# A change to a kernel

A Trainium2 kernel in raw Bass. Each change is traced through the code before it is run; then its result is given, and at the end why.

## The inputs

From the reference program:

~~~python
D_MODEL = 2048
BATCH = 1
SEQ = 256
DEPTH = 1
HEAD_DIM = 128
GRID_W = 64
Q_BLOCK = 128
A_Q_HEADS = 8
A_KV_HEADS = 2
A_GROUP = A_Q_HEADS // A_KV_HEADS
B_HEADS = 8
WIN_ROWS_MAX = 8
WIN_COLS = 16
A_WIDTH = A_Q_HEADS * HEAD_DIM
B_WIDTH = B_HEADS * HEAD_DIM
MIX_WIDTH = A_WIDTH + B_WIDTH
A_KV_WIDTH = A_KV_HEADS * HEAD_DIM
IN_WIDTH = A_WIDTH + 2 * A_KV_WIDTH + 3 * B_WIDTH
D_FF = 4 * D_MODEL
PLE_DIM = 256
ROPE_THETA = 10000.0
ROPE_AXIS_DIM = HEAD_DIM // 2
NORM_EPS = 1e-6
CTX_LEN = 256
D_CONV = D_MODEL // 2
CONV_WIDTH = 31
CONV_PAD = (CONV_WIDTH - 1) // 2
D_HGRN = D_MODEL // 2
HGRN_HEAD_DIM = 128
HGRN_HEADS = D_HGRN // HGRN_HEAD_DIM
HGRN_CHUNK = 64
D_FF_2 = 4 * D_MODEL
N_MOD = 6
EPS = 1e-6
D_IN = 5 * D_HGRN + 2 * D_CONV + 2 * D_MODEL
_drawn_inputs = setup_inputs
def setup_inputs(seed=0):
    out = dict(first_inputs(seed))
    for name, value in second_inputs(seed + 1).items():
        if name != "x":
            out[name + "_2"] = value
    return out
def setup_inputs(seed=0):
    import zlib
    import numpy as np
    out = dict(_drawn_inputs(seed))
    spreads = {}
    factors = {'q_norm': 3.73,
     'k_norm': 3.203,
     'pre_ple_norm': 5.635,
     'ctx_2': 8.0,
     'c_ctx_2': 8.0,
     'b_mod_2': 3.637,
     'norm_pre_mix_2': 5.952,
     'norm_post_mix_2': 7.9,
     'norm_pre_mlp_2': 6.643,
     'norm_post_mlp_2': 7.849,
     'conv_dw_b_2': 64.0,
     'conv_ln_g_2': 64.0,
     'conv_ln_b_2': 200.0,
     'hgrn_lb_logits_2': 8.0,
     'hgrn_norm_g_2': 8.0}
    for name, (base, spread) in spreads.items():
        noise = np.random.default_rng([zlib.crc32(name.encode()), seed]).standard_normal(out[name].shape)
        drawn = base * np.exp(spread * noise) if base else spread * noise
        out[name] = __import__('jax').numpy.asarray(drawn.astype(out[name].dtype))
    for name, factor in factors.items():
        out[name] = (out[name] * factor).astype(out[name].dtype)
    return out
~~~

## The kernel

This version passes the check below. Parts that the changes do not touch are left out, as marked.

~~~python
from contextlib import ExitStack
import numpy as np
import concourse.bass as bass
from concourse import mybir
ALU = mybir.AluOpType
ACT = mybir.ActivationFunctionType
F32 = mybir.dt.float32
F32R = mybir.dt.float32r
I8 = mybir.dt.int8
AX_X = mybir.AxisListType.X
P = 128
T = 256
TH = T // P
D = 2048
KT = D // P
NCH = 512
HD = 128
# ... lines 18 to 25 left out
EPS = 1e-6
# ... lines 27 to 30 left out
NSLOT = 4
X_PARTS = [(0, 1), (1, 2), (2, 4), (4, 8)]
N_WARM = 11
NMOD = 6
# ... lines 35 to 38 left out
COL = {}
# ... lines 40 to 45 left out
STACK = 4
# ... lines 47 to 51 left out
MODS = ["normc", "norm3", "norm4"]
NORMS = ["norm0", "norm1", "norm2"] + MODS
POSTS = ["post0", "post1", "post2", "post3", "post4"]
def turned_inputs(a):
    def by_column(name):
        v = np.asarray(a[name], np.float32).reshape(-1)
        if name in ("c_2", "c_ctx_2"):
            return np.repeat(v.reshape(-1, ROWS_OF).T, STACK, axis=0)
        return v.reshape(-1, P).T
    columns = np.concatenate([by_column(name) for name, _ in VECS], 1)
    assert columns.shape == (P, NCOL)
    turned = {"x_turned": a["x"][0].reshape(T, KT, P).transpose(2, 1, 0),
# ... lines 64 to 70 stand in the diff
    t = np.arange(T)
    n = HD // 4
    freq = (np.float32(10000.0) ** (-np.arange(n, dtype=np.float32) / np.float32(n))).astype(np.float32)
# ... lines 74 to 88 left out
    split = []
# ... lines 90 to 102 left out
        for th in range(TH):
# ... lines 104 to 114 left out
def build(nc, I, out):
    ctx = ExitStack()
    with ctx:
# ... lines 118 to 120 left out
        def at(name, shape, dt, offset):
            size = int(np.prod(shape[1:])) * (1 if dt == I8 else 4)
            assert offset + size <= limit, (name, offset + size, limit)
            return nc.alloc_sbuf_tensor_at(name, shape, dt, offset=offset)
# ... lines 125 to 131 left out
        K = 1024
        raw = sb("raw", [P, NSLOT, 2, NCH], F32)
        whi_at = cursor[0]
        whi = sb("whi", [P, NSLOT, 2, NCH], F32R)
        wlo_at = cursor[0]
        wlo = sb("wlo", [P, NSLOT, 2, NCH], F32R)
        xhi_at = cursor[0]
        xhi = sb("xhi", [P, KT, T], F32R)
        xlo_at = cursor[0]
        xlo = sb("xlo", [P, KT, T], F32R)
        hhi_at = cursor[0]
        hhi = sb("hhi", [P, KT, T], F32R)
        hlo_at = cursor[0]
        hlo = sb("hlo", [P, KT, T], F32R)
        res_at = cursor[0]
        res = sb("res", [P, TH, D], F32)
# ... lines 148 to 151 left out
        mcol = sb("mcol", [P, 5, KT], F32)
        modT = sb("modT", [P, NMOD * KT], F32)
# ... lines 154 to 159 left out
        tcol = sb("tcol", [P, 2, 2, T], F32)
        stat = sb("stat", [P, 128], F32)
# ... lines 162 to 169 left out
        xs = at("xs", [P, TH, D], F32, work_at + 16 * K)
        yrow = at("yrow", [P, TH, D], F32, work_at)
        gbc = at("gbc", [P, D], F32, work_at + 32 * K)
        rrow = at("rrow", [P, TH, NCH], F32, work_at + 32 * K)
        sqrow = at("sqrow", [P, TH, NCH], F32, work_at + 36 * K)
        erow = at("erow", [P, TH, D], F32, work_at + 16 * K)
        trow = at("trow", [P, TH, D], F32, work_at + 16 * K)
        tjunk = at("tjunk", [P, D], F32, work_at + 32 * K)
        cjunk = at("cjunk", [P, D], F32, hhi_at)
        gbc1 = at("gbc1", [P, D], F32, hlo_at)
        gbc2 = at("gbc2", [P, D], F32, work_at)
        y3row = at("y3row", [P, TH, NCH], F32, xhi_at)
# ... lines 182 to 190 stand in the diff
        pturned = at("pturned", [P, PLE // P, T], F32, work_at + 56 * K)
        xturned = at("xturned", [P, KT, T], F32, hhi_at)
        xjunk = [at("xjunk0", [P, D], F32, work_at + 4 * K), at("xjunk1", [P, D], F32, work_at + 22 * K)]
        MSLOT = 4
# ... lines 195 to 265 left out
        ps = ctx.enter_context(nc.psum_tensor("ps", [P, 8, NCH], F32))
        TB = [4, 5]
        MB = 6
        landed = [sem(f"landed{i}") for i in range(NSLOT)]
        hi_done = sem("hi_done")
        lo_done = sem("lo_done")
        pe_done = sem("pe_done")
        acc_free = sem("acc_free")
        t_done = sem("t_done")
        t_free = sem("t_free")
        t_hi = sem("t_hi")
        x_lo = sem("x_lo")
# ... lines 278 to 314 left out
        ms_done = sem("ms_done")
        rstd_done = sem("rstd_done")
        mcol_done = sem("mcol_done")
# ... lines 318 to 322 left out
        ht_in = sem("ht_in")
# ... lines 324 to 384 left out
        S = {}
# ... lines 386 to 389 left out
            S["res", k] = sem(f"res_{k}")
# ... lines 391 to 394 left out
            S["sq", k] = sem(f"sq_{k}")
        S["y", "post2"] = sem("y_post2")
        y2_sum = sem("y2_sum")
        yx_sum = sem("yx_sum")
        half_done = sem("half_done")
# ... lines 400 to 408 left out
        SS, SQ = 52, 120
        Y2, YX, X2 = 96, 104, 112
# ... lines 411 to 414 left out
        PART_LOADS = D // (2 * ROWS_OF)
        NSB = DFF // D
        plan = {}
# ... lines 418 to 438 left out
        MODQ, MOD_AT, SUM_AT, RED_AT = [], {}, {}, {}
# ... lines 440 to 465 left out
        def mix_slots(table, first, n, f):
            def run(qs):
                return lambda: [f(q) for q in (qs if isinstance(qs, list) else [qs])]
            at_slot = {8 * c + u: qs for (name, c), row in table.items() if name == "mix" for u, qs in row.items()}
            return {u: run(at_slot[first + u]) for u in range(n) if first + u in at_slot}
        def merge(*extras):
            out = {}
            for e in extras:
                for u, f in e.items():
                    out.setdefault(u, []).append(f)
# ... lines 476 to 481 stand in the diff
        def place(table):
            out = {}
            for a, f in table.items():
                out.setdefault(a // 8, {})[a % 8] = f
            return out
        def slots(table, first, n=8):
            return {s - first: f for s, f in table.items() if first <= s < first + n}
# ... lines 489 to 492 left out
        TG = {}
# ... lines 494 to 500 left out
        def by_blocks(k, i, c):
            return c < 3 and (k == "mlp2" and i != 1)
# ... lines 503 to 529 left out
            def chunk(w, p, col, n=8, s=0, extra=()):
                for u in range(n):
                    load(w[:, u, :, bass.ds(col, NCH)], p + u, s + u)
                    if u in extra:
                        extra[u]()
# ... lines 535 to 610 left out
        def _(act):
            def split(p, s):
                if isinstance(p, int) and p >= n_pieces:
                    return
                act.wait_ge(landed[s % NSLOT], (p - s % NSLOT) * 4 + 16)
                if not (isinstance(p, int) and p < NSLOT):
                    act.wait_ge(pe_done, p - (NSLOT - 1))
                nc.scalar.activation(whi[:, s % NSLOT], raw[:, s % NSLOT], ACT.Copy).then_inc(hi_done, 1)
            def chunk(p, evac=None, n=8, s=0, extra=(), held=0):
                for u in range(n):
                    if u in extra:
                        extra[u]()
                    if u < n - held:
                        split(p + (3 + u), s + 3 + u)
                if evac:
                    act.wait_ge(pe_done, p + n)
                    evac()
# ... lines 628 to 737 left out
            def psum_squares(k, c, g):
                for th in range(TH):
                    ins = nc.scalar.activation(erow[:, th, c * NCH:(c + 1) * NCH], ps[:, bank(g) + th], ACT.Square,
                                               accum_out=stat[:, SS + 4 * th + c:SS + 4 * th + c + 1])
                ins.then_inc(S["sq", k], 1)
# ... lines 743 to 758 left out
            def norm1_square():
                act.wait_ge(S["res", "post0"], 4)
                nc.scalar.activation(yrow[:, 0], res[:, 0], ACT.Square, accum_out=stat[:, 0:1]).then_inc(ss_done, 1)
            def mlp(k, u0, scale, extras):
                p0, g0 = plan[k]
                t0 = TG[k][0]
                for i in range(NSB):
                    for j, (kind, c) in enumerate(SEQ):
                        g = g0 + len(SEQ) * i + j
# ... lines 768 to 773 stand in the diff
                            act.wait_ge(ht_out, 16 * (n + 1))
                            act.wait_ge(t_free, t0 + 8 * i + 2 * c)
                            for g in range(STACK):
                                src = bass.AP(hidden_blocks.tensor, g * TH * STACK * BLK,
                                              [[STACK * TH * STACK * BLK, BLK], [BLK * STACK * TH * STACK * BLK, STACK], [1, TH * STACK * BLK]])
                                act.dma_start(hgather[BLK * g:BLK * (g + 1)].rearrange("p i t k b -> p i (t k b)"), src).then_inc(ht_in, 16)
                        def blocks_high(c, i):
                            n = VIA.index((k, i, c))
                            act.wait_ge(ht_in, 16 * STACK * (n + 1))
                            for th in range(TH):
                                nc.scalar.activation(hhi[:, 4 * c:4 * c + 4, th * P:(th + 1) * P].rearrange("p k (i b) -> p k i b", b=BLK),
                                                     hgather[:, :, th].rearrange("p i k b -> p k i b"), ACT.Copy).then_inc(t_hi, 1)
# ... lines 786 to 791 left out
                        def relu(c=c, i=i, g=g):
                            act.wait_ge(sq_done, i * 8 + (2 * (u0 + c) + 2))
                            if scale and i == 0 and c == 0:
                                act.wait_ge(rstd_done, RMS["norm1"] + 1)
                            for th in range(TH):
                                ins = nc.scalar.activation(rrow[:, th], ps[:, bank(g) + th], ACT.Relu,
                                                           scale=stat[:, 8 + th:9 + th] if scale else 1.0)
                            ins.then_inc(acc_free, 1)
                        evac = relu if kind == "U" else evac_to(yrow, c * NCH, g) if i == 0 else None
# ... lines 801 to 807 stand in the diff
            def context_in():
                act.wait_ge(spill, 16)
                act.dma_start(trow[:], rows_of(I["ctx_2"][0])).then_inc(ctx_in, 16)
            def context_square(th):
                act.wait_ge(ctx_in, 16)
                act.wait_ge(ss_done, 2 * WHOLE["normc"] + th)
                nc.scalar.activation(tjunk[:], trow[:, th], ACT.Square, accum_out=stat[:, th:th + 1]).then_inc(ss_done, 1)
# ... lines 815 to 817 left out
            def mod_high(k, g, dst, gain, shift):
                t0 = TG[k][0]
# ... lines 820 to 824 left out
                for j in range(2):
                    kt = 2 * g + j
                    ins = nc.scalar.activation(tcol[:, g % 2, j], ps[:, TB[(t0 + g) % 2], j * T:(j + 1) * T], ACT.Identity,
                                               scale=gain[:, kt:kt + 1], bias=shift[:, kt:kt + 1])
# ... lines 829 to 1149 left out
            def row_squares(th):
                act.wait_ge(reload, 32)
                act.wait_ge(merged, 4)
                if th:
                    act.wait_ge(S["sq", "norm4"], th)
                nc.scalar.activation(x2junk[:], res[:, th], ACT.Square, accum_out=stat[:, X2 + th:X2 + th + 1]).then_inc(S["sq", "norm4"], 1)
            def scaled_squares(c):
                act.wait_ge(acc_free, g0 + c + 3)
                if c:
                    act.wait_ge(y2_sum, c if c < 3 else 4)
                for th in range(TH):
# ... lines 1161 to 1186 stand in the diff
                    act.wait_ge(S["sq", "post4"], c)
                for th in range(TH):
                    ins = nc.scalar.activation(ojunk[:, th], yrow[:, th, c * NCH:(c + 1) * NCH], ACT.Square,
# ... lines 1190 to 1198 stand in the diff
                act.wait_ge(last_sum, th + 1)
                nc.scalar.activation(ojunk[:, th], yrow[:, th, 3 * NCH:], ACT.Square, accum_out=stat[:, SS + 4 * th + 3:SS + 4 * th + 4])\
                    .then_inc(last_sq, 1)
        @block.tensor
        def _(pe):
            def turn(t, parts):
                if t >= 2:
                    pe.wait_ge(t_free, t - 1)
                for c, src in parts:
                    ins = nc.tensor.transpose(ps[:, TB[t % 2], c:c + P], src, ident)
                ins.then_inc(t_done, 1)
            def norm_turn(k, g, xs=xs):
                turn(TG[k][0] + g, [(j * T + th * P, xs[:, th, (2 * g + j) * P:(2 * g + j + 1) * P])
                                    for j in range(2) for th in range(TH)])
            def chunk(p, g, hi, lo, n=8, s=0, par=None, inserts=None, tokens=None):
                par = g if par is None else par
                pe.wait_ge(acc_free, g + 1)
                for u in range(n):
# ... lines 1217 to 1219 left out
                    def products(m, a, b):
                        for th in range(TH):
                            for k in range(2):
                                kt = 2 * u + k
                                ins = nc.tensor.matmul(ps[:, bank(par) + th], a[:, kt, th * P:(th + 1) * P],
                                                       b[:, (s + u) % NSLOT, k], start=(kt == 0 and m == 0),
                                                       stop=(kt == 2 * n - 1 and m == 2))
                        return ins
                    if high_ready:
                        high_ready()
                    pe.wait_ge(hi_done, p + (u + 1))
                    products(0, hi, whi)
                    if low_ready:
                        low_ready()
# ... lines 1234 to 1240 stand in the diff
                        kt = 2 * u + k
                        ins = nc.tensor.matmul(ps[:, bank(g) + th], a[:, kt, th * P:(th + 1) * P], b[:, u % NSLOT, k],
                                               start=kt == 0 and m == 0, stop=kt == KT - 1 and m == 2)
                    return ins
                for u in range(8 - NSLOT):
                    pe.wait_ge(hi_done, p + u + 1)
                    for th in range(TH):
                        products(u, th, 0, hi, whi)
                    for th in range(TH):
                        products(u, th, 1, lo, whi)
                    pe.wait_ge(lo_done, p + u + 1)
# ... lines 1252 to 1257 stand in the diff
                    pe.wait_ge(lo_done, p + u + 1)
                    ins = products(u, 0, 2, hi, wlo)
                ins.then_inc(half_done, 1)
                for u in range(8 - NSLOT, 8):
                    products(u, 1, 0, hi, whi)
                    products(u, 1, 1, lo, whi)
                    products(u, 1, 2, hi, wlo).then_inc(pe_done, 1)
            def high_of(k, u):
                return lambda: pe.wait_ge(t_hi, TG[k][1] + u + 1)
# ... lines 1267 to 1356 left out
            for c in range(4):
                chunk(p0 + c, g0 + c, hhi, hlo, n=1, s=c,
                      inserts={2: {0: lambda: [turn1(0), turn1(1)]}, 3: {0: lambda: turn1(2)}}.get(c, {}))
# ... lines 1360 to 1363 left out
            def mlp(k, u0, extras, first):
                p0, g0 = plan[k]
                t0 = TG[k][0]
                for i in range(NSB):
                    for j, (kind, c) in enumerate(SEQ):
                        def turn_hidden(c=SEQ[j - 1][1], i=i):
                            pe.wait_ge(sq_done, i * 8 + (2 * (u0 + c) + 4))
                            for h in range(2):
# ... lines 1372 to 1377 left out
                                ins.then_inc(t_done, 1 + (skipped(k, i, c) if c == 3 and h == 0 else 0))
                        def hidden(u, i=i):
                            m = i * 8 + (u // 2 * 2 + 2 if by_blocks(k, i, u // 2) else u + 1)
# ... lines 1381 to 1386 stand in the diff
                        chunk(p0 + 8 * n, g0 + n, *st,
                              inserts=merge(extras.get(n, {}), {3: turn_hidden} if 1 <= j <= 4 and not by_blocks(k, i, j - 1) else {}, sum_inserts(k, n)),
                              tokens=first if n == 0 else {u: hidden(u) for u in range(8)} if kind == "D" and c == 0 else {})
                for f in sum_inserts(k, len(SEQ) * NSB).values():
                    f()
            def context_turn(g):
                pe.wait_ge(S["xn", "normc"], 1)
                pe.wait_ge(S["xm", "normc"], 1)
# ... lines 1395 to 1526 left out
                def parts(hh, d, th):
                    c, c2 = (2 * pair + hh) * HD, (pair % 2 * 2 + hh) * HD
                    return rows5r[:, RF + d, th, c:c + HD], LFR[pair // 2][:, d, th, c2:c2 + HD]
# ... lines 1530 to 1628 left out
            for c in range(4):
                chunk(p0 + 4 * c, g0 + c, hhi[:, HH:KT], hlo[:, HH:KT], n=4,
                      inserts=merge(slots(ho_slots, 4 * c, 4), mix_slots(SUM_AT, 16 + 4 * c, 4, mod_turn)),
                      tokens={} if c else {u: (high_of("o2", u), low_of("o2", u)) for u in range(4)})
            p0, g0 = plan["wo2"]
            def wo_rest(u):
                for g in {2: (6,), 3: (7,)}.get(u, ()):
                    y_turn(g)
# ... lines 1637 to 1656 stand in the diff
            def step(ins):
                steps[0] += 1
                ins.then_inc(dve_step, 1)
                dve.wait_ge(dve_step, steps[0])
            def split(p, s):
                if isinstance(p, int) and p >= n_pieces:
                    return
                dve.wait_ge(hi_done, p + 1)
                nc.vector.tensor_tensor(wlo[:, s % NSLOT], raw[:, s % NSLOT], whi[:, s % NSLOT].bitcast(F32), ALU.subtract)\
                    .then_inc(lo_done, 1)
# ... lines 1667 to 1675 left out
            def plain_low(k, g, gain, hi, lo):
                t0, h0 = TG[k]
                dve.wait_ge(t_hi, h0 + g + 1)
                for j in range(2):
                    kt = 2 * g + j
# ... lines 1681 to 1831 left out
            def chunk_mean_square(k, at):
                dve.wait_ge(S["sq", k], 4)
                step(nc.vector.tensor_reduce(stat[:, 0:2], stat[:, at:at + 8].rearrange("p (h c) -> p h c", c=4), AX_X, ALU.add))
                nc.vector.tensor_scalar(stat[:, 4:6], stat[:, 0:2], 1.0 / D, EPS, ALU.mult, ALU.add).then_inc(ms_done, 1)
# ... lines 1836 to 1846 left out
            def post_res(k, row, c):
                dve.wait_ge(rstd_done, RMS[k] + 1)
                cs = slice(c * NCH, (c + 1) * NCH)
                for th in range(TH):
                    ins = nc.vector.scalar_tensor_tensor(out=res[:, th, cs], in0=row[:, th, cs], scalar=stat[:, 8 + th:9 + th],
                                                         in1=res[:, th, cs], op0=ALU.mult, op1=ALU.add)
                ins.then_inc(S["res", k], 1)
# ... lines 1854 to 1874 left out
            def mlp(k, u0, extras):
                p0, g0 = plan[k]
                t0, h0 = TG[k]
                for i in range(NSB):
                    for j, (kind, c) in enumerate(SEQ):
# ... lines 1880 to 1885 left out
                        def blocks_low(c, i):
                            for th in range(TH):
                                dve.wait_ge(t_hi, i * 8 + (h0 + 2 * c + th + 1))
                                cs = slice(th * P, (th + 1) * P)
                                nc.vector.tensor_tensor(hlo[:, 4 * c:4 * c + 4, cs].rearrange("p k (i b) -> p k i b", b=BLK),
                                                        hgather[:, :, th].rearrange("p i k b -> p k i b"),
                                                        hhi[:, 4 * c:4 * c + 4, cs].rearrange("p k (i b) -> p k i b", b=BLK).bitcast(F32),
                                                        ALU.subtract).then_inc(t_free, 1)
                        def turned(c=SEQ[j - 1][1], i=i):
                            for h in range(2):
                                dve.wait_ge(t_hi, i * 8 + (h0 + 2 * c + h + 1))
                                kt = 4 * c + 2 * h
                                nc.vector.tensor_tensor(hlo[:, kt:kt + 2], ps[:, TB[(t0 + h) % 2]].rearrange("p (a b) -> p a b", a=2),
                                                        hhi[:, kt:kt + 2].bitcast(F32), ALU.subtract).then_inc(t_free, 1)
                        def down(c=c, g=g0 + n):
                            for th in range(TH):
                                y = yrow[:, th, c * NCH:(c + 1) * NCH]
                                ins = nc.vector.tensor_tensor(y, ps[:, bank(g) + th], y, ALU.add)
                            ins.then_inc(acc_free, 1)
# ... lines 1905 to 1911 stand in the diff
                dve.wait_ge(m_red, n_ctx_units)
                nc.vector.tensor_tensor(modT[:, 0:NX], mps[:, 0:NX, 0], bmod[:, 0:NX], ALU.add)
                nc.vector.tensor_tensor(modT1[:], mps[:, 0:NX, 1], bmod[:, 0:NX], ALU.add).then_inc(mod_out, 1)
            def mod_gain(n, part, c, gain):
                nc.vector.scalar_tensor_tensor(out=mcol[:, n], in0=(modT1 if c else modT)[:, part * KT:(part + 1) * KT], scalar=1.0, in1=col(gain),
                                               op0=ALU.add, op1=ALU.mult).then_inc(mcol_done, 1)
# ... lines 1918 to 1941 left out
                nc.vector.tensor_scalar(dst[:, 1], src[:, 1], stat[:, 9:10], None, ALU.mult).then_inc(S["xm", k], 1)
            def mod_low(k, g, hi, lo):
                dve.wait_ge(t_hi, TG[k][1] + g + 1)
                nc.vector.tensor_tensor(lo[:, 2 * g:2 * g + 2], tcol[:, g % 2], hi[:, 2 * g:2 * g + 2].bitcast(F32), ALU.subtract)\
                    .then_inc(x_lo, 1)
# ... lines 1947 to 1975 left out
                nc.vector.tensor_tensor(res[:, :, cs], res[:, :, cs], yrow[:, :, cs], ALU.add).then_inc(S["res", "post1"], 1)
# ... lines 1977 to 2167 left out
            def y_low(g):
                t0, h0 = TG["y"]
# ... lines 2170 to 2188 left out
            def row_mean_square():
                dve.wait_ge(S["sq", "norm4"], TH)
# ... lines 2191 to 2244 stand in the diff
                nc.vector.tensor_tensor(mcol[:, 4], modT[:, NM:], col("norm_post_mlp_2"), ALU.mult).then_inc(mcol_done, 1)
            def post4_gain(c):
                dve.wait_ge(S["sq", "post4"], c + 1)
                dve.wait_ge(gb_out, 32)
                cs = slice(c * NCH, (c + 1) * NCH)
# ... lines 2250 to 2262 stand in the diff
                dve.wait_ge(last_sum, th + 1)
                nc.vector.tensor_tensor(y3row[:, th], y, gbc4[:, cs], ALU.mult).then_inc(S["yg", "post4"], 1)
                dve.wait_ge(S["sq", "post4"], 3)
                dve.wait_ge(last_sq, th + 1)
                step(nc.vector.tensor_reduce(stat[:, th:th + 1], stat[:, SS + 4 * th:SS + 4 * th + 4], AX_X, ALU.add))
                nc.vector.tensor_scalar(stat[:, 4 + th:5 + th], stat[:, th:th + 1], 1.0 / D, EPS, ALU.mult, ALU.add).then_inc(ms_done, 1)
            def last_rows(th):
                dve.wait_ge(rstd_done, RMS["post4"] + 1 + th)
# ... lines 2271 to 2280 left out
        def _(pool):
            half = stat[:, 64:80]
# ... lines 2283 to 2287 left out
            def rstd(k):
                pool.wait_ge(ms_done, RMS[k] + 1)
                nc.gpsimd.tensor_tensor(stat[:, 8:10], stat[:, 4:6], stat[:, 64:66], ALU.pow).then_inc(rstd_done, 1)
# ... lines 2291 to 2349 left out
            nc.gpsimd.tensor_tensor(stat[:, 50:52], stat[:, 48:50], stat[:, 64:66], ALU.pow).then_inc(ln_pow, 1)
            keys(1)
# ... lines 2352 to 2363 stand in the diff
                nc.gpsimd.tensor_tensor(stat[:, 8 + th:9 + th], stat[:, 4 + th:5 + th], half[:, 0:1], ALU.pow).then_inc(rstd_done, 1)
INPUTS = ["x", "p", "pre_mix_norm", "w_in", "q_norm", "k_norm", "rel_pos_bias", "w_o", "post_mix_norm", "pre_mlp_norm",
# ... lines 2366 to 2376 left out
    I = {name: nc.dram_tensor(name, a.shape, mybir.dt.from_np(a.dtype), kind="ExternalInput").ap()
         for name, a in arrays.items()}
# ... lines 2379 to 2382 left out
~~~

## The check

Each version is built for the chip and then run in the instruction-level simulator with its race detector on. The run must end, and the outputs must be finite and agree with the reference within bounds. A version can fail by a data race, a semaphore race, a deadlock, NaN or inf, wrong values, a read of memory that it has not written, or a refusal by the build. The simulator fills memory that was never written with NaN and refuses most reads of bytes that still belong to an earlier tile.

## Change 1, to the kernel above

~~~diff
--- before.py
+++ after.py
@@ -64,7 +64,7 @@
               "p_turned": a["p"][0, 0].reshape(T, PLE // P, P).transpose(2, 1, 0),
               "gain_columns": columns[:, 0:KT], "vector_columns": columns[:, KT:]}
     return {k: np.ascontiguousarray(v) for k, v in turned.items()}
-ROOTS = ["norm0", "post0", "norm1", "normc", "post1", "norm2", "post2", "norm3", "post3", "norm4", "post4"]
+ROOTS = ["norm0", "post0", "norm1", "normc", "post1", "norm2", "post2", "norm3", "post3", "norm4", "post3b", "norm4b", "post4"]
 RMS = {k: n for n, k in enumerate(ROOTS)}
 WHOLE = {k: n for n, k in enumerate(("norm0", "norm1", "normc", "post1", "norm2"))}
 def shape_constants():
@@ -182,9 +182,9 @@
         gbc4 = at("gbc4", [P, D], F32, work_at + 16 * K)
         ojunk = at("ojunk", [P, TH, NCH], F32, work_at + 24 * K)
         sig = at("sig", [P, TH, NCH], F32, tcol_at)
-        yjunk = at("yjunk", [P, TH, NCH], F32, xlo_at)
-        djunk = at("djunk", [P, TH, NCH], F32, xlo_at + 4 * K)
-        x2junk = at("x2junk", [P, D], F32, xlo_at + 8 * K)
+        yjunk = at("yjunk", [P, TH, NCH], F32, xlo_at + 8 * K)
+        djunk = at("djunk", [P, TH, NCH], F32, xlo_at + 12 * K)
+        x2junk = at("x2junk", [P, D], F32, xlo_at)
         rjunk = at("rjunk", [P, TH, NCH], F32, work_at + 44 * K)
         crow = at("crow", [P, TH, D], F32, xhi_at)
         hrow = at("hrow", [P, TH, D], F32, xlo_at)
@@ -476,6 +476,8 @@
             return {u: (lambda fs=fs: [f() for f in fs]) for u, fs in out.items()}
         def bank(g):
             return 2 * (g % 2)
+        HALF_ROWS = [(0, 0), (0, 1), (1, 0), (1, 1), (0, 2), (1, 2), (0, 3), (1, 3)]
+        HALF_OF = {th_c: q for q, th_c in enumerate(HALF_ROWS)}
         EBANK = (4, 0)
         def ctx_group(c):
             return plan["ctx"][1] + c if c < 4 else plan["ctxb"][1] + c - 4
@@ -768,6 +770,8 @@
                         def blocks_out(c=j - 1, i=i):
                             n = VIA.index((k, i, c))
                             act.wait_ge(ht_done, n + 1)
+                            if n:
+                                act.wait_ge(ht_in, 16 * STACK * n)
                             act.dma_start(hidden_blocks, hturned[:].rearrange("p g t k b -> p g (t k b)")).then_inc(ht_out, 16)
                         def blocks_in(c=j - 1, i=i):
                             n = VIA.index((k, i, c))
@@ -801,7 +805,7 @@
                         chunk(p0 + 8 * (len(SEQ) * i + j), evac,
                               extra=merge(extras.get(len(SEQ) * i + j, {}), {} if j < 1 or j > 4 else
                                           {3: blocks_out, 6: blocks_in} if by_blocks(k, i, j - 1) else {TURN_U: turned},
-                                          {1: lambda i=i, j=j: blocks_high(j - 2, i)} if 2 <= j <= 4 and by_blocks(k, i, j - 2) else {}))
+                                          {3: lambda i=i, j=j: blocks_high(j - 2, i)} if 2 <= j <= 4 and by_blocks(k, i, j - 2) else {}))
             def embedding_out():
                 act.wait_ge(acc_free, plan["mlp1"][1] + 2)
                 act.dma_start(e_scratch, erow[:]).then_inc(spill, 16)
@@ -1161,26 +1165,49 @@
                     ins = nc.scalar.activation(yjunk[:, th], yrow[:, th, c * NCH:(c + 1) * NCH], ACT.Square,
                                                accum_out=stat[:, Y2 + 4 * th + c:Y2 + 4 * th + c + 1])
                 ins.then_inc(y2_sum, 1)
-            def last_squares(g):
-                act.wait_ge(y2_sum, 3)
-                for th, (count, done) in enumerate(((0, y2_sum), (7, S["sq", "post3"]))):
-                    if count:
-                        act.wait_ge(yx_sum, count)
-                    nc.scalar.activation(erow[:, th, 3 * NCH:], ps[:, bank(g) + th], ACT.Square,
-                                         accum_out=stat[:, SS + 4 * th + 3:SS + 4 * th + 4]).then_inc(done, 1)
-            def norm4_row(c):
-                act.wait_ge(rstd_done, RMS["norm4"] + 1)
-                act.wait_ge(S["res", "post3"], c + 1)
-                cs = slice(c * NCH, (c + 1) * NCH)
-                nc.scalar.activation(xs[:, 0, cs], res[:, 0, cs], ACT.Copy, scale=stat[:, 10:11]).then_inc(S["xn", "norm4"], 1)
+            last_wo = g0 + 3
+            def half_squares(th):
+                if th:
+                    act.wait_ge(pe_done, plan["mlp2"][0])
+                else:
+                    act.wait_ge(half_done, 1)
+                nc.scalar.activation(erow[:, th, 3 * NCH:], ps[:, bank(last_wo) + th], ACT.Square,
+                                     accum_out=stat[:, SS + 4 * th + 3:SS + 4 * th + 4]).then_inc(S["sq", "post3"], 1)
+            def half_scaled_squares(th):
+                act.wait_ge(yx_sum, 7 + 2 * th)
+                act.wait_ge(y2_sum, 3 + th)
+                ins = nc.scalar.activation(yjunk[:, th], yrow[:, th, 3 * NCH:], ACT.Square, accum_out=stat[:, Y2 + 4 * th + 3:Y2 + 4 * th + 4])
+                ins.then_inc(acc_free if th else y2_sum, 1)
+            def half_high(q):
+                th, c = HALF_ROWS[q]
+                t0 = TG["norm4"][0]
+                if q == 0:
+                    act.wait_ge(mcol_done, 4)
+                act.wait_ge(t_done, t0 + q + 1)
+                if q >= 2:
+                    act.wait_ge(x_lo, 8 * MODS.index("norm4") + q - 1)
+                slot = tcol[:, q % 2].rearrange("p a b -> p (a b)").rearrange("p (k t) -> p k t", t=P)
+                for j in range(4):
+                    kt = 4 * c + j
+                    ins = nc.scalar.activation(slot[:, j], ps[:, TB[(t0 + q) % 2], j * P:(j + 1) * P], ACT.Identity,
+                                               scale=mcol[:, 2, kt:kt + 1], bias=modT[:, 3 * KT + kt:3 * KT + kt + 1])
+                ins.then_inc(t_free, 1)
+                act.wait_ge(t_free, t0 + q + 1)
+                nc.scalar.activation(xhi[:, 4 * c:4 * c + 4, th * P:(th + 1) * P], slot, ACT.Copy).then_inc(t_hi, 1)
             wo_slots = {1: lambda: y_high(4), 2: lambda: y_high(5), 4: lambda: y_high(6), 5: lambda: y_high(7),
                         10: lambda: row_squares(0), 14: lambda: row_squares(1),
                         **{8 * c + 12: (lambda c=c: scaled_squares(c)) for c in range(3)}}
             for c in range(4):
-                chunk(p0 + 8 * c, lambda c=c, g=g0 + c: psum_squares("post3", c, g) if c < 3 else last_squares(g), extra=slots(wo_slots, 8 * c))
-            scaled_squares(3)
-            norm4_row(0)
-            norm4_row(1)
+                chunk(p0 + 8 * c, (lambda c=c, g=g0 + c: psum_squares("post3", c, g)) if c < 3 else None, extra=slots(wo_slots, 8 * c),
+                      held=3 if c == 3 else 0)
+            half_squares(0)
+            half_scaled_squares(0)
+            for u in range(3):
+                split(plan["mlp2"][0] + u, u)
+            half_squares(1)
+            half_high(0)
+            half_scaled_squares(1)
+            half_high(1)
             def post4_squares(c):
                 act.wait_ge(acc_free, plan["mlp2"][1] + len(SEQ) * NSB - 4 + c + 3)
                 if c:
@@ -1190,9 +1217,7 @@
                                                accum_out=stat[:, SS + 4 * th + c:SS + 4 * th + c + 1])
                 ins.then_inc(S["sq", "post4"], 1)
             last = 8 * (len(SEQ) * NSB - 4)
-            high4 = lambda g: mod_high("norm4", g, xhi, mcol[:, 2], modT[:, 3 * KT:4 * KT])
-            mlp("mlp2", 16, False, place({0: lambda: [high4(0), high4(1)], 1: lambda: [norm4_row(2), high4(2)], 2: lambda: [norm4_row(3), high4(3)],
-                                          **{g: (lambda g=g: high4(g + 1)) for g in range(3, 7)},
+            mlp("mlp2", 16, False, place({1: lambda: [half_high(2), half_high(3)], **{q - 2: (lambda q=q: half_high(q)) for q in range(4, 8)},
                                           142: lambda: gate_column_out(1, 5), 150: lambda: gate_row_in(1, gbc4),
                                           **{last + 8 * c + 10: (lambda c=c: post4_squares(c)) for c in range(3)}}))
             for th in range(TH):
@@ -1234,7 +1259,7 @@
                     products(1, lo, whi)
                     pe.wait_ge(lo_done, p + (u + 1))
                     products(2, hi, wlo).then_inc(pe_done, 1)
-            def last_chunk(p, g, hi, lo):
+            def last_chunk(p, g, hi, lo, inserts=None):
                 pe.wait_ge(acc_free, g + 1)
                 def products(u, th, m, a, b):
                     for k in range(2):
@@ -1252,6 +1277,8 @@
                     products(u, 0, 2, hi, wlo)
                     products(u, 1, 2, hi, wlo).then_inc(pe_done, 1)
                 for u in range(8 - NSLOT, 8):
+                    if inserts and u in inserts:
+                        inserts[u]()
                     pe.wait_ge(hi_done, p + u + 1)
                     products(u, 0, 0, hi, whi)
                     products(u, 0, 1, lo, whi)
@@ -1381,6 +1408,9 @@
                             return (lambda: pe.wait_ge(t_hi, TG[k][1] + m)), (lambda: pe.wait_ge(t_free, t0 + m))
                         st = (xhi, xlo) if kind == "U" else (hhi, hlo)
                         n = len(SEQ) * i + j
+                        if k == "mlp2" and n == 0:
+                            first_by_halves(p0, g0, *st)
+                            continue
                         if k == "mlp2" and n == len(SEQ) * NSB - 1:
                             last_chunk(p0 + 8 * n, g0 + n, *st)
                             continue
@@ -1637,20 +1667,51 @@
                 pe.wait_ge(t_free, TG["y"][0] + u + 1)
             chunk(p0, g0, hhi, hlo, inserts=mix_slots(SUM_AT, 32, 8, mod_turn),
                   tokens={u: (high_of("y", u), lambda u=u: wo_rest(u)) for u in range(8)})
-            for c in range(1, 4):
+            for c in (1, 2):
                 chunk(p0 + 8 * c, g0 + c, hhi, hlo, inserts=mix_slots(SUM_AT, 32 + 8 * c, 8, mod_turn))
-            def norm4_turn(g):
-                pe.wait_ge(S["xn", "norm4"], g // 2 + 1)
-                pe.wait_ge(S["xm", "norm4"], g // 2 + 1)
-                norm_turn("norm4", g, xs)
-            norm4_turn(0)
-            norm4_turn(1)
-            def mlp2_rest(u):
-                if u + 2 < 8:
-                    norm4_turn(u + 2)
-                pe.wait_ge(x_lo, 16 + u + 1)
-            mlp("mlp2", 16, {},
-                {u: (high_of("norm4", u), lambda u=u: mlp2_rest(u)) for u in range(8)})
+            last_chunk(p0 + 24, g0 + 3, hhi, hlo, inserts=mix_slots(SUM_AT, 56, 8, mod_turn))
+            assert all(u >= 8 - NSLOT for u in mix_slots(SUM_AT, 56, 8, mod_turn))
+            def half_turn(q):
+                th, c = HALF_ROWS[q]
+                pe.wait_ge(S["xm", "norm4"], q + 1)
+                turn(TG["norm4"][0] + q, [(j * P, xs[:, th, (4 * c + j) * P:(4 * c + j + 1) * P]) for j in range(4)])
+            def first_by_halves(p, g, hi, lo):
+                pe.wait_ge(acc_free, g + 1)
+                def products(u, th, m, a, b):
+                    for k in range(2):
+                        kt = 2 * u + k
+                        ins = nc.tensor.matmul(ps[:, bank(g) + th], a[:, kt, th * P:(th + 1) * P], b[:, u % NSLOT, k],
+                                               start=kt == 0 and m == 0, stop=kt == KT - 1 and m == 2)
+                    return ins
+                def parts(u, halves):
+                    q = max(HALF_OF[th, u // 2] for th in halves)
+                    pe.wait_ge(t_hi, TG["norm4"][1] + q + 1)
+                    pe.wait_ge(hi_done, p + u + 1)
+                    for th in halves:
+                        products(u, th, 0, hi, whi)
+                    pe.wait_ge(x_lo, 8 * MODS.index("norm4") + q + 1)
+                    for th in halves:
+                        products(u, th, 1, lo, whi)
+                    pe.wait_ge(lo_done, p + u + 1)
+                    for th in halves:
+                        ins = products(u, th, 2, hi, wlo)
+                    if 1 in halves:
+                        ins.then_inc(pe_done, 1)
+                half_turn(0)
+                half_turn(1)
+                for u in range(NSLOT):
+                    parts(u, (0,))
+                    if u >= 2:
+                        half_turn(u)
+                for u in range(NSLOT):
+                    parts(u, (1,))
+                    if u != 2:
+                        half_turn({0: 4, 1: 5, 3: 6}[u])
+                for u in range(NSLOT, 8):
+                    parts(u, (0, 1))
+                    if u == NSLOT:
+                        half_turn(7)
+            mlp("mlp2", 16, {}, None)
         @block.vector
         def _(dve):
             steps = [0]
@@ -1905,7 +1966,7 @@
                         chunk(p0 + 8 * n, down if kind == "D" and i and (k == "mlp1" or n < len(SEQ) * NSB - 1) else None,
                               extra=merge(extras.get(n, {}), mod_totals(k, n), mod_extra(k, n, mod_product),
                                           {} if j < 1 or j > 4 else {2: blocks_turned} if by_blocks(k, i, j - 1) else {TURN_U: turned},
-                                          {1: lambda i=i, j=j: blocks_low(j - 2, i)} if 2 <= j <= 4 and by_blocks(k, i, j - 2) else {}))
+                                          {3: lambda i=i, j=j: blocks_low(j - 2, i)} if 2 <= j <= 4 and by_blocks(k, i, j - 2) else {}))
             NM, NP, NX = 5 * KT, 4 * KT, 2 * KT
             bmod = col("b_mod_2", NMOD * KT)
             def mod_of_mixer():
@@ -2191,54 +2252,87 @@
                 nc.vector.tensor_scalar(stat[:, X2 + 2:X2 + 4], stat[:, X2:X2 + 2], 1.0 / D, None, ALU.mult).then_inc(dve_step, 1)
                 steps[0] += 1
             def post3_gain(c):
-                if c < 3:
-                    dve.wait_ge(S["sq", "post3"], c + 1)
+                dve.wait_ge(S["sq", "post3"], c + 1)
                 if c == 0:
                     dve.wait_ge(gb_out, 16)
                     dve.wait_ge(reload, 32)
                     dve.wait_ge(merged, 4)
                 cs = slice(c * NCH, (c + 1) * NCH)
                 b = bank(g0 + c)
-                if c < 3:
-                    nc.vector.tensor_tensor(yrow[:, :, cs], ps[:, b:b + 2], gbc[:, cs].unsqueeze(1).to_broadcast([P, TH, NCH]),
-                                            ALU.mult).then_inc(acc_free, 1)
-                else:
-                    nc.vector.tensor_tensor(yrow[:, 1, cs], ps[:, b + 1], gbc[:, cs], ALU.mult).then_inc(yx_sum, 1)
-                    dve.wait_ge(y2_sum, 4)
-                    nc.vector.tensor_tensor(yrow[:, 0, cs], ps[:, b], gbc[:, cs], ALU.mult).then_inc(acc_free, 1)
-                    chunk_mean_square("post3", SS)
+                nc.vector.tensor_tensor(yrow[:, :, cs], ps[:, b:b + 2], gbc[:, cs].unsqueeze(1).to_broadcast([P, TH, NCH]),
+                                        ALU.mult).then_inc(acc_free, 1)
                 if c:
-                    dve.wait_ge(yx_sum, 2 * c + (c == 3))
+                    dve.wait_ge(yx_sum, 2 * c)
                 dve.wait_ge(acc_free, g0 + c + 3)
                 for th in range(TH):
                     nc.vector.tensor_tensor_reduce(out=djunk[:, th], in0=res[:, th, cs], in1=yrow[:, th, cs], scale=1.0, scalar=0.0,
                                                    op0=ALU.mult, op1=ALU.add,
                                                    accum_out=stat[:, YX + 4 * th + c:YX + 4 * th + c + 1]).then_inc(yx_sum, 1)
-            def norm4_mean_square():
-                r, q, d, a, b = stat[:, 8:10], stat[:, 116:118], stat[:, 118:120], stat[:, 88:90], stat[:, 90:92]
-                dve.wait_ge(yx_sum, 9)
-                dve.wait_ge(y2_sum, 5)
-                step(nc.vector.tensor_reduce(stat[:, 116:120], stat[:, Y2:Y2 + 16].rearrange("p (h c) -> p h c", c=4), AX_X, ALU.add))
-                dve.wait_ge(rstd_done, RMS["post3"] + 1)
+            last_cols = slice(3 * NCH, D)
+            def half_gain(th):
+                if th:
+                    dve.wait_ge(pe_done, plan["mlp2"][0])
+                else:
+                    dve.wait_ge(half_done, 1)
+                dve.wait_ge(S["sq", "post3"], 4 + th)
+                nc.vector.tensor_tensor(yrow[:, th, last_cols], ps[:, bank(g0 + 3) + th], gbc[:, last_cols], ALU.mult).then_inc(yx_sum, 1)
+                step(nc.vector.tensor_reduce(stat[:, th:th + 1], stat[:, SS + 4 * th:SS + 4 * th + 4], AX_X, ALU.add))
+                nc.vector.tensor_scalar(stat[:, 4 + th:5 + th], stat[:, th:th + 1], 1.0 / D, EPS, ALU.mult, ALU.add).then_inc(ms_done, 1)
+            def half_dot(th):
+                dve.wait_ge(yx_sum, 7 + 2 * th)
+                nc.vector.tensor_tensor_reduce(out=djunk[:, th], in0=res[:, th, last_cols], in1=yrow[:, th, last_cols], scale=1.0, scalar=0.0,
+                                               op0=ALU.mult, op1=ALU.add,
+                                               accum_out=stat[:, YX + 4 * th + 3:YX + 4 * th + 4]).then_inc(yx_sum, 1)
+            def half_mean_square(th):
+                r, q, d, a, b = (stat[:, n + th:n + th + 1] for n in (8, 116, 118, 88, 90))
+                dve.wait_ge(yx_sum, 8 + 2 * th)
+                if th:
+                    dve.wait_ge(acc_free, g0 + 6)
+                else:
+                    dve.wait_ge(y2_sum, 4)
+                step(nc.vector.tensor_reduce(q, stat[:, Y2 + 4 * th:Y2 + 4 * th + 4], AX_X, ALU.add))
+                step(nc.vector.tensor_reduce(d, stat[:, YX + 4 * th:YX + 4 * th + 4], AX_X, ALU.add))
+                dve.wait_ge(rstd_done, RMS["post3b" if th else "post3"] + 1)
                 step(nc.vector.tensor_tensor(a, q, r, ALU.mult))
                 step(nc.vector.scalar_tensor_tensor(out=b, in0=d, scalar=2.0, in1=a, op0=ALU.mult, op1=ALU.add))
                 step(nc.vector.scalar_tensor_tensor(out=a, in0=b, scalar=1.0 / D, in1=r, op0=ALU.mult, op1=ALU.mult))
-                step(nc.vector.tensor_tensor(b, a, stat[:, X2 + 2:X2 + 4], ALU.add))
-                nc.vector.tensor_scalar(stat[:, 4:6], b, 0.0, EPS, ALU.max, ALU.add).then_inc(ms_done, 1)
-            def norm4_row(c):
-                post_res("post3", yrow, c)
-                dve.wait_ge(rstd_done, RMS["norm4"] + 1)
-                dve.wait_ge(S["res", "post3"], c + 1)
+                step(nc.vector.tensor_tensor(b, a, stat[:, X2 + 2 + th:X2 + 3 + th], ALU.add))
+                nc.vector.tensor_scalar(stat[:, 4 + th:5 + th], b, 0.0, EPS, ALU.max, ALU.add).then_inc(ms_done, 1)
+            def half_row(q):
+                th, c = HALF_ROWS[q]
                 cs = slice(c * NCH, (c + 1) * NCH)
-                nc.vector.tensor_scalar(xs[:, 1, cs], res[:, 1, cs], stat[:, 11:12], None, ALU.mult).then_inc(S["xm", "norm4"], 1)
+                nc.vector.scalar_tensor_tensor(out=res[:, th, cs], in0=yrow[:, th, cs], scalar=stat[:, 8 + th:9 + th],
+                                               in1=res[:, th, cs], op0=ALU.mult, op1=ALU.add).then_inc(S["res", "post3"], 1)
+                dve.wait_ge(rstd_done, RMS["norm4b" if th else "norm4"] + 1)
+                dve.wait_ge(S["res", "post3"], q + 1)
+                nc.vector.tensor_scalar(xs[:, th, cs], res[:, th, cs], stat[:, 10 + th:11 + th], None, ALU.mult).then_inc(S["xm", "norm4"], 1)
+            def half_low(q):
+                th, c = HALF_ROWS[q]
+                dve.wait_ge(t_hi, TG["norm4"][1] + q + 1)
+                ks = slice(4 * c, 4 * c + 4)
+                slot = tcol[:, q % 2].rearrange("p a b -> p (a b)").rearrange("p (k t) -> p k t", t=P)
+                nc.vector.tensor_tensor(xlo[:, ks, th * P:(th + 1) * P], slot, xhi[:, ks, th * P:(th + 1) * P].bitcast(F32), ALU.subtract)\
+                    .then_inc(x_lo, 1)
             wo_slots = {1: lambda: y_low(4), 2: lambda: y_low(5), 4: lambda: y_low(6), 5: lambda: y_low(7), 20: row_mean_square, 31: norm4_gain}
             for c in range(4):
-                chunk(p0 + 8 * c, lambda c=c: post3_gain(c), extra=merge(slots(wo_slots, 8 * c), mix_slots(RED_AT, 32 + 8 * c, 8, mod_total),
+                chunk(p0 + 8 * c, (lambda c=c: post3_gain(c)) if c < 3 else None, held=3 if c == 3 else 0, extra=merge(slots(wo_slots, 8 * c), mix_slots(RED_AT, 32 + 8 * c, 8, mod_total),
                                                                                              mix_slots(MOD_AT, 32 + 8 * c, 8, mod_product)))
-            norm4_mean_square()
-            norm4_row(0)
-            norm4_row(1)
-            low4 = lambda g: mod_low("norm4", g, xhi, xlo)
+            m0 = plan["mlp2"][0]
+            half_gain(0)
+            half_dot(0)
+            half_mean_square(0)
+            half_row(0)
+            half_row(1)
+            split(m0, 0)
+            half_gain(1)
+            half_dot(1)
+            half_low(0)
+            half_mean_square(1)
+            split(m0 + 1, 1)
+            half_low(1)
+            half_row(2)
+            half_row(3)
+            split(m0 + 2, 2)
             def last_mods():
                 dve.wait_ge(m_red, len(UNITS))
                 step(nc.vector.tensor_tensor(modT[:, NM:], mps[:, NM:, 0], bmod[:, NM:], ALU.add))
@@ -2250,13 +2344,13 @@
                 nc.vector.tensor_tensor(yrow[:, :, cs], yrow[:, :, cs], gbc4[:, cs].unsqueeze(1).to_broadcast([P, TH, NCH]), ALU.mult)\
                     .then_inc(S["yg", "post4"], 1)
             last = 8 * (len(SEQ) * NSB - 4)
-            mlp("mlp2", 16, place({0: lambda: [low4(0), norm4_row(2)], 1: lambda: [low4(1), norm4_row(3)],
-                               **{g: (lambda g=g: low4(g)) for g in range(2, 8)}, 137: last_mods, **{last + 8 * c + 13: (lambda c=c: post4_gain(c)) for c in range(3)}}))
+            mlp("mlp2", 16, place({0: lambda: half_row(4), 1: lambda: [half_low(2), half_row(5), half_low(3)], 2: lambda: [half_row(6), half_low(4)],
+                               3: lambda: [half_row(7), half_low(5)], 4: lambda: half_low(6), 5: lambda: half_low(7), 137: last_mods, **{last + 8 * c + 13: (lambda c=c: post4_gain(c)) for c in range(3)}}))
             def last_half(th):
                 b = bank(plan["mlp2"][1] + len(SEQ) * NSB - 1) + th
                 y, cs = yrow[:, th, 3 * NCH:], slice(3 * NCH, D)
                 if th == 0:
-                    dve.wait_ge(half_done, 1)
+                    dve.wait_ge(half_done, 2)
                 else:
                     dve.wait_ge(pe_done, n_pieces)
                 nc.vector.tensor_tensor(y, ps[:, b], y, ALU.add).then_inc(last_sum, 1)
@@ -2352,12 +2446,13 @@
             for pair in range(NPAIR):
                 pool.wait_ge(on_ms, pair + 1)
                 nc.gpsimd.tensor_tensor(stat[:, 44:48], stat[:, 40:44], stat[:, 64:68], ALU.pow).then_inc(on_rstd, 1)
-            rstd("post3")
-            pool.wait_ge(ms_done, RMS["norm4"] + 1)
-            nc.gpsimd.tensor_tensor(stat[:, 10:12], stat[:, 4:6], stat[:, 64:66], ALU.pow).then_inc(rstd_done, 1)
+            for th in range(TH):
+                for at_col, k in ((8, ("post3", "post3b")), (10, ("norm4", "norm4b"))):
+                    pool.wait_ge(ms_done, RMS[k[th]] + 1)
+                    nc.gpsimd.tensor_tensor(stat[:, at_col + th:at_col + th + 1], stat[:, 4 + th:5 + th], half[:, 0:1], ALU.pow).then_inc(rstd_done, 1)
             for i in range(NSB):
                 mlp(i, "mlp2")
-            pool.wait_ge(rstd_done, RMS["norm4"] + 1)
+            pool.wait_ge(rstd_done, RMS["norm4b"] + 1)
             nc.gpsimd.tensor_tensor(stat[:, 12:14], stat[:, 10:12], stat[:, 64:66], ALU.pow).then_inc(half_set, 1)
             for th in range(TH):
                 pool.wait_ge(ms_done, RMS["post4"] + 1 + th)
~~~

### Trace

1. Hunks in order.
- `ROOTS` gains `post3b`, `norm4b`.
- `yjunk`/`djunk` move to xlo+8K/+12K, `x2junk` to xlo+0..8K.
- `HALF_ROWS`/`HALF_OF` are new.
- ACT `blocks_out` gains an `ht_in` wait, and `blocks_high` moves to slot 3.
- ACT: `last_squares` and `norm4_row` give way to `half_squares`, `half_scaled_squares`, `half_high`; the third wo2 chunk has `held=3`.
- PE: `last_chunk` gets inserts and serves wo2's last group; `first_by_halves` replaces mlp2 group 0.
- DVE: `blocks_low` moves to slot 3; `half_gain`, `half_dot`, `half_mean_square`, `half_row`, `half_low` are new; `half_done` threshold becomes 2.
- Pool: four one-column pow instructions.

2. Root counts. Pool's order is post3, norm4, post3b, norm4b, equal to `ROOTS`. DVE raises `ms_done` in `half_gain(0)`, `half_mean_square(0)`, `half_gain(1)`, `half_mean_square(1)`: the same order. Is stat[4] overwritten while Pool reads it? `half_mean_square(0)` waits `rstd_done` for post3 before its last write. Column 5 likewise waits post3b. `half_gain(1)` writes 5 while Pool may read only 4. Closed.

3. `yx_sum`. `post3_gain` c=0..2 gives 2, 4, 6; `half_gain(0)` 7, `half_dot(0)` 8, `half_gain(1)` 9, `half_dot(1)` 10. Waits are 7+2th and 8+2th: 7, 9, 8, 10, all incremented by one engine in order. `y2_sum`: `scaled_squares` 0..2 gives 3, `half_scaled_squares(0)` gives 4; waits 3, 4 and 4 agree. `S["sq","post3"]`: 1, 2, 3, then 4, 5; `half_gain` waits 4+th.

4. `acc_free`. Group g frees to g+3. Group g0+2 gives g0+5 on DVE; `half_scaled_squares(1)` on ACT gives g0+6 only after `yx_sum` 9, which follows both gains' reads of that bank pair except `half_gain(1)` itself, whose completion is that 9. ACT's own reads precede in FIFO order and DVE waited on them through sq. Does mlp2 group 0 need g0+6? It waits g+1 = g0+5 and uses the pair of g0+2. Group 1 waits g0+6. Sound.

5. PSUM collision: `half_squares(0)` and `half_gain(0)` read bank b while PE fills b+1 in the th=1 phase. The Trainium skill's PSUM page makes collision a matter of bank and quadrant; these are different banks. ACT then DVE on bank b are ordered by sq 4. For th=1 ACT waits `pe_done` of `plan["mlp2"][0]`, all wo2 pieces done, and DVE waits sq 5.

6. Aliasing in xlo (16K, 1K per kt). `half_low(0)` writes kt 0..3, bytes 0..4K, while ACT may still write `yjunk[:,1]` at 10..12K: disjoint. This is why the junk tiles moved. `x2junk` 0..8K was finished before `row_mean_square`, which waits sq norm4. `half_low(4)` writes kt 8..11 after `half_mean_square(1)` waited `acc_free` g0+6, so `yjunk` is done; `djunk` in kt 12..15 is reached by `half_low(6)`, same engine, after `yx_sum` 10.

7. `erow` and `xs` share work+16K. `half_row(0)` writes xs[:,0,0:512], over `psum_squares(0)`, waited with sq 1. `half_squares(1)` writes row 1 columns 1536 up; `half_row(7)` writes there after sq 5. `half_row(6)` is covered by sq 4. `res` was read whole by `row_squares`, waited too.

8. Turns. `half_turn(q)` waits xm q+1, and `turn` waits `t_free` t0+q-1, which is `half_high(q-2)`. Four 128-column transposes fill 512 columns of bank 4 or 5. `half_high(q)` raises `t_free` after four reads, waits its own value, copies tcol to xhi, raises `t_hi`. For q≥2 the wait is `x_lo` 16+q-1, that is `half_low(q-2)`, so tcol slot q%2 is free. The view is 2·256 = 4·128. `half_high(0)` waits `mcol_done` 4; how many gains precede lies partly in left-out lines, though five mcol rows with the last in `last_mods` make 4 consistent.

9. Deadlock in group 0, by hand.
- ACT before mlp2: splits m0..m0+2 need `pe_done` up to m0-1, given by `last_chunk`'s last phase. `half_squares(1)` waits m0. DVE's `split(m0,0)` waits on ACT's split, which needs only `half_gain(0)`.
- PE: turns 0, 1 need rows 0, 1. parts(0..1, th0) need `half_high(0)`, `half_low(0)`, lo m0+2. parts(2,0) needs q=1. Turn 2 needs row 2, issued by DVE before mlp. parts(3,0) needs splits m0+3, at u=0 on both engines, with `pe_done` m0. Turn 3 needs row 3.
- parts(0,1) needs q=2: ACT u=1 runs `half_high(2)`, `half_high(3)` before split m0+4, and DVE u=1 `half_low(2)`. `pe_done` m0+1 frees slot 0. Turn 4 needs row 4 (DVE u=0); turn 5 needs row 5 (u=1).
- parts(2,1) needs `half_low(3)`; turn 6 needs row 6 at DVE u=2, behind split m0+4, which needs `pe_done` m0+1: met.
- parts(4) needs q=max(4,5)=5: `half_high(5)` at ACT u=3, behind split m0+5 (`pe_done` m0+2): met. Turn 7 needs row 7 at u=3. parts(6) needs `half_high(7)` at u=5, behind split m0+7 (`pe_done` m0+4): met.
No cycle.

10. Accumulation flags: each th has its own bank, start at kt=0 m=0 in its own phase, and transposes go to other banks. `pe_done` rises only with th=1, in piece order, so slots are kept through both phases.

11. `continue` drops `sum_inserts("mlp2", 0)`. Is a sum placed there? `SUM_AT` is left out. The trailing call `sum_inserts(k, len(SEQ) * NSB)` suggests a one-chunk lag, and `norm4_gain` at slot 31 needs the earlier mod parts finished, so chunk 0 is plausibly empty. The assertion on slots 56..63 likewise rests on the unseen table.

12. Blocks. `blocks_out(n)` waits `ht_in` 64n, whose DMAs were issued at slot 6 of the previous chunk. `blocks_high` and `blocks_low` at slot 3 precede `blocks_in` at slot 6, which waits `t_free` 2c. In chunk j=4, `blocks_high(2)` must precede `turned(3)`; that needs `TURN_U` above 3, which is not printed. PE reads c=2 at u=4, after both engines' slot 3: no cycle.

13. `half_done`: wo2 gives 1, mlp2's last chunk 2; `last_half` now waits 2. DVE's `chunk` taking `held` is in left-out lines.

14. Weighing: no printed line gives a fault. The riskiest access is `half_low(0)` in xlo beside ACT's live `yjunk`, closed by the moved offset `xlo_at + 8 * K`. Remaining doubt is `TURN_U`, the dropped sum inserts and `held`. The forecast is a pass; a hang would be the likeliest alternative.

Verdict before the run: it passes the check (chance of passing: 77 in 100).

### Result

The version passed the check. It also gave the right result on a Trainium2 chip.

## Why change 1 passed

A near version failed with a data race:

~~~text
PsumBankConflict: PSUM bank conflict (core 0): Activation READ(ps) and the earlier DVE READ(ps) both use PSUM bank 0, partitions 0-31, and nothing orders them: the earlier instruction is DVE instruction #1836 and engine Activation is only synchronized with DVE instructions through #1832.
Prior Instruction I-24910 : DVE TensorTensor wait:S[half_done]>=1 out=[dt.float32@yrow_72_set+1536:[[4096, 128], [1, 512]]] in=[dt.float32@ps_set:[[4096, 128], [1, 512]], dt.float32@gbc_73_set+1536:[[2048, 128], [1, 512]]] op=AluOpType.mult  update:S[yx_sum]++1
[cut]
~~~

From that version to this one:

~~~diff
--- before.py
+++ after.py
@@ -771,4 +771,6 @@
                             n = VIA.index((k, i, c))
                             act.wait_ge(ht_done, n + 1)
+                            if n:
+                                act.wait_ge(ht_in, 16 * STACK * n)
                             act.dma_start(hidden_blocks, hturned[:].rearrange("p g t k b -> p g (t k b)")).then_inc(ht_out, 16)
                         def blocks_in(c=j - 1, i=i):
@@ -2273,6 +2275,6 @@
                 else:
                     dve.wait_ge(half_done, 1)
+                dve.wait_ge(S["sq", "post3"], 4 + th)
                 nc.vector.tensor_tensor(yrow[:, th, last_cols], ps[:, bank(g0 + 3) + th], gbc[:, last_cols], ALU.mult).then_inc(yx_sum, 1)
-                dve.wait_ge(S["sq", "post3"], 4 + th)
                 step(nc.vector.tensor_reduce(stat[:, th:th + 1], stat[:, SS + 4 * th:SS + 4 * th + 4], AX_X, ALU.add))
                 nc.vector.tensor_scalar(stat[:, 4 + th:5 + th], stat[:, th:th + 1], 1.0 / D, EPS, ALU.mult, ALU.add).then_inc(ms_done, 1)
~~~

The easiest place to break was the last wo2 group, which two engines read from the same PSUM bank. Both `half_squares(0)` on ACT and `half_gain(0)` on DVE wait for `half_done` to reach 1, so both become ready together, and both read `ps[:, bank(...) + 0]`.

In this version `half_gain` executes `dve.wait_ge(S["sq", "post3"], 4 + th)` before its multiply. `half_squares(th)` raises that semaphore on its own completion: three earlier increments come from `psum_squares`, so the waited values are 4 and 5. ACT's read has therefore ended before DVE's read starts, for both halves.

The near version placed the same wait one line later, after the multiply and before the reduction. It protected the `stat` sums but not the bank. The message names the DVE TensorTensor with `wait:S[half_done]>=1`, reading `ps_set` in bank 0 and raising `yx_sum`: that is `half_gain(0)`. The Activation READ is likely `half_squares(0)`; its instruction is not printed.

The deciding rule stands in the message and in the Trainium skill's PSUM page: two different engines may not use one bank and quadrant at once, and two reads count. PE filling the other half at the same time is allowed because it writes the next bank.

The trace in hindsight. Step 5 decided it: "ACT then DVE on bank b are ordered by sq 4" names exactly the wait that the near version lacked before its read. Its final ranking put the `yjunk` overlap first instead.

Two steps contain false words. Step 1: "the third wo2 chunk has `held=3`"; the code says `c == 3`, the fourth chunk. Step 12: "issued at slot 6 of the previous chunk" fails for c=0 of a later i, whose preceding transfer is the c=2 one of an earlier i.

Steps 8, 11, 12 and 13 rested partly on left-out lines. The pass settles for the simulator the doubts about `mcol_done`, the dropped `sum_inserts`, `TURN_U` and DVE's `held`.

To carry over. When an evacuation is split so that ACT and DVE both read the same PSUM bank after one PE semaphore, check that the second reader waits on the first reader's completion before its PSUM read, not merely before it uses the first reader's result.
